# A change to a kernel

A Trainium2 kernel in raw Bass. Each change is traced through the code before it is run; then its result is given, and at the end why.

## The inputs

From the reference program:

~~~python
D_MODEL = 1024
BATCH = 1
SEQ = 512
DEPTH = 1
CHUNK = 64
N_META = 16
Q_BLOCK = 128
HEAD_DIM = 64
ROPE_DIM = HEAD_DIM // 4
ROPE_THETA = 500000.0
SB_HEADS = 8
DSA_HEADS = 8
KV_LATENT = 128
NOPE_DIM = HEAD_DIM - ROPE_DIM
IDX_HEADS = 8
IDX_DIM = 64
TOPK_MAX = 256
N_GROUPS = 4
EXP_PER_GROUP = 8
N_EXPERTS = N_GROUPS * EXP_PER_GROUP
TOP_E = 2
D_EXPERT = 512
EXPERT_BLOCK = 128
NORM_EPS = 1e-6
SB_W = SB_HEADS * HEAD_DIM
DSA_W = DSA_HEADS * HEAD_DIM
SPLITS = (SB_W, SB_W, SB_W, DSA_W, KV_LATENT, ROPE_DIM, IDX_HEADS * IDX_DIM, IDX_DIM, IDX_HEADS, D_MODEL, D_MODEL)
IN_WIDTH = 3 * SB_W + DSA_W + KV_LATENT + ROPE_DIM + IDX_HEADS * IDX_DIM + IDX_DIM + IDX_HEADS + 2 * D_MODEL
D_MIX = D_MODEL
CONV_CH = D_MIX // 2
CONV_GROUPS = 8
CONV_K = 3
N_HEADS = 8
N_KV_HEADS = 2
ATTN_WIDTH = N_HEADS * HEAD_DIM
KV_WIDTH = N_KV_HEADS * HEAD_DIM
IN_WIDTH_2 = 3 * CONV_CH + ATTN_WIDTH + 2 * KV_WIDTH
WINDOW = 128
BLOCK = 128
N_BUCKETS = 32
MAX_DISTANCE = 128
def setup_inputs(seed=0):
    out = dict(first_inputs(seed))
    for name, value in second_inputs(seed + 1).items():
        if name != "x":
            out[name + "_2"] = value
    return out
def setup_inputs(seed=0):
    import zlib
    import numpy as np
    out = dict(_drawn_inputs(seed))
    spreads = {}
    factors = {'b_group': 2.943,
     'b_router': 2.982,
     'q_norm_g_2': 4.786,
     'k_norm_g_2': 4.656,
     'sinks_2': 200.0}
    for name, (base, spread) in spreads.items():
        noise = np.random.default_rng([zlib.crc32(name.encode()), seed]).standard_normal(out[name].shape)
        drawn = base * np.exp(spread * noise) if base else spread * noise
        out[name] = jnp.asarray(drawn.astype(out[name].dtype))
    for name, factor in factors.items():
        out[name] = (out[name] * factor).astype(out[name].dtype)
    return out
~~~

## The kernel

This version passes the check below. Parts that the changes do not touch are left out, as marked.

~~~python
import numpy as np
import concourse.bass as bass
from concourse import mybir
from concourse.alu_op_type import AluOpType as ALU
from contextlib import ExitStack
from functools import partial
F32 = mybir.dt.float32
F32R = mybir.dt.float32r
U32 = mybir.dt.uint32
I32 = mybir.dt.int32
F16 = mybir.dt.float16
ACT = mybir.ActivationFunctionType
# ... lines 13 to 20 left out
        self.sem, self.by, self.n, self.at, self.total = sem, by, 0, {}, None
# ... lines 22 to 40 left out
    def then_inc(self, sem, value):
        return self
# ... lines 43 to 47 left out
    def wait_ge(self, sem, value):
        if value > self.seen.get(id(sem), 0):
            self.seen[id(sem)] = value
            if not self.counting:
                self.eng.wait_ge(sem, value)
# ... lines 53 to 88 left out
ARENA = 53200
RING = 4096
O_TEMP = 16384
# ... lines 92 to 103 left out
class Stage:
    def __init__(self, counter, name, engines):
        has = engines.split()
        self.pe = counter(name + "_pe") if "pe" in has else None
        self.ac = counter(name + "_act") if "ac" in has else None
        self.dv = counter(name + "_dve") if "dv" in has else None
        self.po = counter(name + "_pool") if "po" in has else None
# ... lines 111 to 120 left out
def build(nc, A, ctx):
    with nc.sbuf_tensor("arena", [128, ARENA], F32) as AR:
# ... lines 123 to 131 left out
    def alias(off, words):
        if (off, words) not in names:
            with ExitStack() as before:
                if off:
                    before.enter_context(nc.sbuf_tensor(f"before_{off}_{words}", [128, off], F32))
                with nc.sbuf_tensor(f"rounded_{off}_{words}", [128, words], F32R) as r:
# ... lines 138 to 141 left out
    def at(off, n):
        return AR[:, off:off + n]
    def at3(off, a, b):
        return AR[:, off:off + a * b].rearrange("p (a b) -> p a b", a=a)
    def short(off, n):
        return AR[:, off:off + n // 2].bitcast(F16)
# ... lines 148 to 171 left out
    o = O_TEMP
# ... lines 173 to 194 left out
    SQ = at3(O_TEMP + 8 * TK, 8, TK)
# ... lines 196 to 210 left out
    d_index_rows, d_query_rows = dma_counter("index_rows"), dma_counter("query_rows")
# ... lines 212 to 214 left out
        sp.dma_start(out=at(off, src.shape[1] if len(src.shape) == 2 else 4096), in_=src).then_inc(*ring[slot](*name))
    FULL, XONLY = halves(TK), [(0, T)]
    def inputs_sp(sp):
        sp.dma_start(out=MT, in_=A["metaT"]).then_inc(*d_gain())
        sp.dma_start(out=VEC, in_=A["vec"]).then_inc(*d_gain())
# ... lines 220 to 222 left out
        sp.dma_start(out=at(0, 1024), in_=A["wp1"][0][:, 0:1024]).then_inc(*d_block())
        sp.dma_start(out=CST[:, 0:C_ONE], in_=A["cst"][:, 0:C_ONE]).then_inc(*d_in())
        sp.dma_start(out=CST[:, C_NEG:C_N], in_=A["cst"][:, C_NEG:C_N]).then_inc(*d_in())
        sp.dma_start(out=at(1024, 3072), in_=A["wp1"][0][:, 1024:4096]).then_inc(*ring[0]("wp1", 0))
        fetch(sp, 1, RING, A["wp1"][1], "wp1", 1)
        sp.dma_start(out=COS, in_=A["cos"]).then_inc(*d_tab())
        sp.dma_start(out=SIN, in_=A["sin"]).then_inc(*d_tab())
        sp.dma_start(out=WUK, in_=A["wukT"]).then_inc(*d_tab())
        sp.dma_start(out=WUV, in_=A["wuv"]).then_inc(*d_tab())
# ... lines 232 to 258 left out
    def norm1_dv(dv):
# ... lines 260 to 265 left out
        for k in range(8):
            dv.wait_ge(*N1.ac["upper", k])
            dv.scalar_tensor_tensor(u_part(k, 1), XT[:, k, :], gain(k), u_part(k, 0).bitcast(F32), ALU.mult, ALU.subtract).then_inc(
                *N1.dv("lower", k))
# ... lines 270 to 307 left out
    def proj_sp(sp):
        sp.wait_ge(*P.dv["split", 3])
        fetch(sp, 0, 0, A["wp1"][2], "wp1", 2)
        sp.wait_ge(*P.dv["split", 7])
        fetch(sp, 1, RING, A["wp1"][3], "wp1", 3)
        sp.wait_ge(*P.dv["split", 11])
# ... lines 314 to 317 left out
        sp.wait_ge(*P.dv["split", 15])
# ... lines 319 to 322 left out
        sp.wait_ge(*P.dv["split", 17])
# ... lines 324 to 330 left out
        sp.dma_start(out=KID[64:128, :], in_=KIX[0:64, :]).then_inc(*d_rot())
# ... lines 332 to 340 left out
    def split_upper(ac, i):
        raw, there = proj_raw(i)
        ac.wait_ge(*there)
        if i >= 3:
            ac.wait_ge(*P.pe["chunk", i - 3])
        ac.activation(parts(WSP1[i % 3], 8)[:, 0], raw, ACT.Copy).then_inc(*P.ac("split", i))
    def split_lower(dv, i):
        raw, there = proj_raw(i)
        v = parts(WSP1[i % 3], 8)
        dv.wait_ge(*there)
        dv.wait_ge(*P.ac["split", i])
        dv.tensor_tensor(v[:, 1], raw, v[:, 0].bitcast(F32), ALU.subtract).then_inc(*P.dv("split", i))
    def proj_pe(pe):
# ... lines 354 to 358 left out
        def project(j, b, hs, base):
            pe.wait_ge(*P.dv["split", j])
            claim(*range(b, b + len(hs)))
            w = parts(WSP1[j % 3], 8)
            for i, (a, n) in enumerate(hs):
                for k in range(8):
                    pe.wait_ge(*N1.dv["lower", k])
# ... lines 366 to 496 left out
            dv.tensor_tensor(t2, PS[:, b, :], si, ALU.mult).then_inc(*P.dv(name, "read"))
# ... lines 498 to 594 left out
    U_LO = [alias(O_TEMP + 2 * TK * y, 2 * TK)[:, :].rearrange("p (k t) -> p k t", k=2)[:, :, META:TK] for y in range(4)]
# ... lines 596 to 611 left out
    def gate_lower(po, i):
        for half in range(2):
            po.wait_ge(*D.ac["upper", i, half])
            po.tensor_tensor(gate_lo(i, half), gate_raw(i, half), GATE_HI[i % 3][half].bitcast(F32), ALU.subtract).then_inc(
                *D.po("lower", i, half))
# ... lines 617 to 693 left out
        ac.activation(e, e, ACT.Exp, scale=-1.0).then_inc(*S.ac())
        ac.wait_ge(*S.ac.now())
        ac.activation(e, e, ACT.Ln, bias=1.0).then_inc(*S.ac(*name))
# ... lines 697 to 742 left out
    def stick_dv(dv):
        for h in range(8):
# ... lines 745 to 752 left out
            if h in (1, 2, 3, 4):
                y = h - 1
                dv.wait_ge(*S.ac["u", y])
                dv.tensor_tensor(U_LO[y], UT[:, 2 * y:2 * y + 2, META:TK],
                                 U_HI[y].bitcast(F32), ALU.subtract).then_inc(*S.dv("u", y))
# ... lines 758 to 766 left out
        po.affine_select(out=x, in_=x, pattern=[[1, 128]], compare_op=ALU.is_gt, fill=0.0,
                         base=0, channel_multiplier=-1).then_inc(*S.po(*name))
# ... lines 769 to 781 left out
    OLAT = at3(O_TEMP + 8 * TK, 8, T)
    YB = QI
    o_va = O_TEMP + 8 * TK + 4 * TK + 4 * T
# ... lines 785 to 805 left out
        sp.dma_start(out=XT[:, :, META:TK], in_=A["xT"].rearrange("(k p) t -> p k t", p=128)).then_inc(*d_x2())
        wait_all(sp, D)
    def sparse_pe(pe):
# ... lines 809 to 814 left out
        def gate():
# ... lines 816 to 818 left out
            for k in range(8):
                pe.wait_ge(*D.po["lower", i, k // 4])
# ... lines 821 to 826 left out
        def index(n):
            nk, np_, w = keys_of(n)
            for j in range(4):
                for i in range(np_):
                    for x in range(2):
                        p0, b = 64 * x, 2 * x + i
                        claim(b)
                        ins = pe.matmul(PS[:, b, 0:w], QI[p0:p0 + 64, j, 128 * n:128 * n + 128],
                                        (KID if x else KIX)[p0:p0 + 64, i * w:i * w + w], True, True)
                        if i == np_ - 1:
                            ins.then_inc(*D.pe("index", n, 2 * j + x))
                        bank[b] = D.ac["index", n, 2 * j + x]
# ... lines 839 to 869 left out
        index(0)
        gate()
        gate()
        for n in range(4):
            if n < 3:
                index(n + 1)
# ... lines 876 to 889 left out
    def sparse_ac(ac):
# ... lines 891 to 898 left out
        def index(n):
            nk, np_, w = keys_of(n)
            for h in range(8):
                b = 2 * (h % 2)
                if n or h > 1:
                    ac.wait_ge(*(D.dv["score", n, h - 2] if h > 1 else D.dv["score", n - 1, h + 6]))
                ac.wait_ge(*D.pe["index", n, h])
                ac.activation(RS[h % 2][:, 0:nk].rearrange("p (a b) -> p a b", a=np_), PS[:, b:b + np_, 0:w], ACT.Relu).then_inc(
                    *D.ac("index", n, h))
        gate_upper(ac, 1)
        index(0)
# ... lines 910 to 912 left out
        before = None
        for n in range(4):
            nk, _, _ = keys_of(n)
            if n < 3:
                index(n + 1)
# ... lines 918 to 945 left out
    def sparse_dv(dv):
# ... lines 947 to 949 left out
        def scores(n):
            sc = SCM[n % 2]
            for h in range(8):
                dv.wait_ge(*D.ac["index", n, h])
# ... lines 954 to 981 left out
        before = None
# ... lines 983 to 1016 left out
    def sparse_po(po):
        made = [1]
        def lower(count):
# ... lines 1020 to 1023 left out
        lower(16)
        wait_all(po, D)
    U = Stage(counter, "up", "pe ac dv")
    o = O_TEMP + 8 * TK
    ZT = [at3(o + 1024 * i, 2, T) for i in range(2)]; o += 2048
    YR = [[alias(x + 2048 * i, 2048) for i in range(2)] for x in (O_TEMP, o)]; o += 4096
# ... lines 1030 to 1032 left out
    assert o_qi + 4 * T + 4096 <= O_TEMP + 21904
# ... lines 1034 to 1045 left out
    def rows_lower(dv, x, i):
        v = parts(YR[x][i], 2)
        dv.wait_ge(*U.ac["y", x, i])
        dv.tensor_tensor(v[:, 1], Y2[x][:, 2 * i:2 * i + 2, :], v[:, 0].bitcast(F32), ALU.subtract).then_inc(*U.dv("y", x, i))
    def split_up(ac, i):
        raw, there, kk = up_raw(i)
        ac.wait_ge(*there)
# ... lines 1053 to 1055 left out
    def split_rest(dv, i):
        raw, there, kk = up_raw(i)
        v = parts(WSPU[i % 4], kk)
        dv.wait_ge(*there)
        dv.wait_ge(*U.ac["w", i])
        dv.tensor_tensor(v[:, 1], raw, v[:, 0].bitcast(F32), ALU.subtract).then_inc(*U.dv("w", i))
# ... lines 1062 to 1064 left out
        sp.dma_start(out=WGR[:, :, 0:36], in_=A["wgr"].rearrange("p (k e) -> p k e", k=8)).then_inc(*d_rt())
        sp.dma_start(out=BGR, in_=A["bgr"]).then_inc(*d_rt())
        sp.dma_start(out=SNK, in_=A["snk"]).then_inc(*d_rt())
        sp.dma_start(out=RB8[0:32, :], in_=A["relb"]).then_inc(*d_rt())
        sp.dma_start(out=HOT[0:32, :], in_=A["hot"]).then_inc(*d_rt())
        sp.dma_start(out=GFF, in_=A["gffn"]).then_inc(*d_rt())
# ... lines 1071 to 1144 left out
    def up_dv(dv):
# ... lines 1146 to 1152 left out
        for m in range(4):
# ... lines 1154 to 1167 left out
            dv.tensor_tensor(v[:, 1], ZT[m % 2], v[:, 0].bitcast(F32), ALU.subtract).then_inc(*U.dv("zr", m))
# ... lines 1169 to 1181 left out
    o = O_TEMP + 2 * RING
# ... lines 1183 to 1238 left out
    PLACES = [(5, O_TEMP + RING), (4, O_TEMP), (1, RING), (7, o_free), (0, 0), (2, 2 * RING), (3, 3 * RING), (6, o_w2x), (8, o_utok)]
# ... lines 1240 to 1245 left out
        sp.dma_start(out=at(off, 4096), in_=A[MATS[i % 3]][i // 3].rearrange(ROWS_IN[i % 3], p=128)).then_inc(
            *ring[s]("expert", i))
# ... lines 1248 to 1268 left out
    def route_pe(pe):
# ... lines 1270 to 1296 left out
        ins.then_inc(*R.pe("index"))
# ... lines 1298 to 1325 left out
    def route_dv(dv):
# ... lines 1327 to 1388 left out
        dv.tensor_tensor(XD, XP, XD, ALU.subtract).then_inc(*R.dv())
# ... lines 1390 to 1405 left out
        dv.tensor_tensor(RBASE, rows, RTM, ALU.subtract).then_inc(*R.dv())
# ... lines 1407 to 1414 left out
        dv.wait_ge(*R.pe["index"])
# ... lines 1416 to 1422 left out
        for i in range(2):
            dv.tensor_copy(XI[64 * i:64 * i + 64, :].bitcast(U32), FILL[64 * i:64 * i + 64, i:32:2]).then_inc(
                *(R.dv("index") if i else R.dv()))
# ... lines 1426 to 1428 left out
        dv.tensor_copy(YI.bitcast(U32), FILL[:, NS:2 * NS]).then_inc(*R.dv("y index"))
# ... lines 1430 to 1433 left out
        dv.tensor_tensor(GF, EV[:, :, 1], EV[:, :, 0], ALU.subtract).then_inc(*R.dv("gap"))
# ... lines 1435 to 1453 left out
        po.indirect_dma_start(out=XR[g % 2], out_offset=None, in_=xu,
                              in_offset=bass.IndirectOffsetOnAxis(ap=XI[:, g:g + 1].bitcast(U32), axis=0),
                              bounds_check=T - 1, oob_is_err=False).then_inc(*d_x[g % 2]("x", g))
    def store_y(po, s, x, inc):
        po.indirect_dma_start(out=yb, out_offset=bass.IndirectOffsetOnAxis(ap=YI[:, s:s + 1].bitcast(U32), axis=0),
                              in_=YS[x], in_offset=None, bounds_check=4 * T + 127, oob_is_err=False).then_inc(*inc)
    def route_po(po):
# ... lines 1461 to 1466 left out
        po.wait_ge(*R.dv["index"])
# ... lines 1468 to 1748 left out
        sp.dma_start(out=rs, in_=RSC).then_inc(*d_bias("rs"))
# ... lines 1750 to 1759 left out
    o = O_TEMP
# ... lines 1761 to 1770 left out
    assert o >= O_TEMP + 16384
    BI = at3(o, 8, 256); o += 2048
    RSC = AR[0:8, o:o + 384]; o += 384
# ... lines 1774 to 1842 left out
    def final_dv(dv, ahead):
        def own():
            dv.wait_ge(*FN.dv.now())
        def rest(k):
            v = parts(HNR[k // 2], 2)
            dv.wait_ge(*F.ac["hn", k])
            dv.scalar_tensor_tensor(v[:, 1, k % 2, :], HNF[:, k, :], MOD[:, k:k + 1], v[:, 0, k % 2, :].bitcast(F32),
                                    ALU.add, ALU.subtract).then_inc(*F.dv("hn", k))
# ... lines 1851 to 1891 left out
    def splits_ac(ac):
        made = [0]
        def ahead(j):
            while made[0] < min(j, 26):
                i = made[0]
                made[0] += 1
                raw, there = mix_raw(i)
                ac.wait_ge(*there)
# ... lines 1900 to 1903 left out
    def splits_dv(dv):
        made = [0]
        def ahead(j):
            while made[0] < min(j, 26):
                i = made[0]
                made[0] += 1
                raw, there = mix_raw(i)
                v = parts(WSPF[i % 4], 8)
                dv.wait_ge(*there)
                dv.wait_ge(*F.ac["w", i])
                dv.tensor_tensor(v[:, 1], raw, v[:, 0].bitcast(F32), ALU.subtract).then_inc(*F.dv("w", i))
# ... lines 1915 to 1920 left out
    def mix_pe(pe):
        final_pe(pe)
        before = [None] * 8
# ... lines 1924 to 1926 left out
        def product(j, b, ks, rows, there):
            w = parts(WSPF[j % 4], 8)
            for k in ks:
                pe.wait_ge(*there(k))
# ... lines 1931 to 2041 left out
        def there(k):
            return F.dv["conv split", k // 2] if k < 4 else F.dv["y split", 3]
        def begin(i):
# ... lines 2045 to 2047 left out
            product(18 + i, b, (0, 1), rows, there)
        before[4:6] = [F.dv["uc", 3], F.dv["yc", 3]]
        before[3] = F.dv["score", 3]
# ... lines 2051 to 2058 left out
        before[0], before[1], before[2], before[6] = F.dv["mean", 3], F.dv["normed", 3], F.dv["normed", 3], F.ac["y square", 3]
        for i in range(8):
# ... lines 2061 to 2066 left out
            for k in ks:
                pe.wait_ge(*there(k))
# ... lines 2069 to 2077 left out
    def mix_ac(ac):
# ... lines 2079 to 2123 left out
        def normed(r):
            ac.wait_ge(*F.dv["normed", r])
            for y in range(2):
                ac.activation(parts(YZ[y], 2)[:, 0, :, 128 * r:128 * r + 128], YT2[:, 2 * y:2 * y + 2, 128 * r:128 * r + 128],
                              ACT.Copy).then_inc(*F.ac("y split", r, y))
        def conv_split(i):
# ... lines 2130 to 2134 left out
            ac.activation(parts(HCR[i], 2)[:, 0], YC[:, 2 * i:2 * i + 2, :], ACT.Copy).then_inc(*F.ac("conv split", i))
# ... lines 2136 to 2172 left out
    def mix_dv(dv):
# ... lines 2174 to 2239 left out
        def split(r):
            for y in range(2):
                v = parts(YZ[y], 2)[:, :, :, 128 * r:128 * r + 128]
                dv.wait_ge(*F.ac["y split", r, y])
                dv.tensor_tensor(v[:, 1], YT2[:, 2 * y:2 * y + 2, 128 * r:128 * r + 128], v[:, 0].bitcast(F32),
                                 ALU.subtract).then_inc(*(F.dv("y split", r) if y else F.dv()))
        def conv_split(i):
            v = parts(HCR[i], 2)
            dv.wait_ge(*F.ac["conv split", i])
            dv.tensor_tensor(v[:, 1], YC[:, 2 * i:2 * i + 2, :], v[:, 0].bitcast(F32), ALU.subtract).then_inc(
                *F.dv("conv split", i))
        dv.wait_ge(*d_bias.end())
        for i in range(12):
# ... lines 2253 to 2278 left out
            if i in SCALES:
                split(SCALES[i])
# ... lines 2281 to 2288 left out
        split(2)
        means(3)
        normed(3)
        split(3)
# ... lines 2293 to 2304 left out
    KEYS = at3(O_TEMP + 1536, 16, 128)
    xs = nc.dram_tensor("xs", [128, 8, 512], F32, kind="Internal").ap()
    hs = nc.dram_tensor("hs", [128, 8, 512], F32, kind="Internal").ap()
    DT, SMALL_T = 320, 64
    gd = nc.dram_tensor("gd", [128, 32, DT, 4], F32, kind="Internal").ap()
    o = O_TEMP + 1536
# ... lines 2311 to 2315 left out
    assert o <= 2 * O_TEMP
    o = 2 * O_TEMP
# ... lines 2318 to 2363 left out
    PARTS16 = short(OW + 4640, 2 * DT).rearrange("p (s t) -> p s t", s=2)
# ... lines 2365 to 2368 left out
    FH = [alias(O_TEMP + 9216 + 1024 * k, 1024) for k in range(5)] + [alias(O_EQ + 1024 * k, 1024) for k in range(3)]
    WQH = [alias(O_TEMP, 1024), alias(O_EQ + 3072, 1024)]
    o = O_TEMP + 9216 + 5 * 1024
    FU = [o, 0, 2048, 2 * RING, 2 * RING + 2048, RING, RING + 2048, 0]
    assert o + 2048 <= 2 * O_TEMP
    FUH = [alias(x, 1024) for x in FU]
    FUL = [alias(x + 1024, 1024) for x in FU]
    FP = [at(3 * RING + DT * i, DT) for i in range(8)]
# ... lines 2377 to 2379 left out
    def query_rows(k):
        return FH[k][:, :].rearrange("p (s t) -> p s t", s=2)
# ... lines 2382 to 2399 left out
        sp.dma_start(out=KEYS, in_=A["keysT"]).then_inc(*d_keys())
# ... lines 2401 to 2403 left out
        sp.dma_start(out=xs, in_=X).then_inc(*d_xs("xs"))
        sp.dma_start(out=hs, in_=H2).then_inc(*d_xs("hs"))
# ... lines 2406 to 2413 left out
    def keys_pe(pe):
# ... lines 2415 to 2427 left out
        for c in range(16):
# ... lines 2429 to 2433 left out
            for k in range(8):
                pe.wait_ge(*Y.ac["rows", k])
                pe.matmul(PS[:, f, :], w[0][:, k, :], query_rows(k)[:, 0, :], k == 0, False)
            pe.wait_ge(*Y.po["wq", c])
            for k in range(8):
                pe.matmul(PS[:, f, :], w[1][:, k, :], query_rows(k)[:, 0, :], False, False)
            for k in range(8):
                pe.wait_ge(*K.dv["rows", k])
                ins = pe.matmul(PS[:, f, :], w[0][:, k, :], query_rows(k)[:, 1, :], False, k == 7)
# ... lines 2443 to 2446 left out
        for u in range(8):
            pe.wait_ge(*Y.po["lower", u])
# ... lines 2449 to 2453 left out
            for k in range(8):
                hv = query_rows(k)[:, :, 0:DT]
                for i, (x, y) in enumerate(THREE):
                    ins = pe.matmul(PS[:, u % 3, 0:DT], w[x][:, k, :], hv[:, y, :], k == 0 and i == 0, k == 7 and i == 2)
# ... lines 2458 to 2460 left out
    def out_first(ac, u):
        ac.wait_ge(*Y.pe["product", u])
        ac.activation(FP[u], PS[:, u % 3, 0:DT], ACT.Gelu_apprx_tanh).then_inc(*Y.ac("out", u))
    def keys_ac(ac):
# ... lines 2465 to 2480 left out
        for k in range(8):
            ac.wait_ge(*N3.dv["out", k])
            ac.activation(query_rows(k)[:, 0], H2[:, k, :], ACT.Identity, bias=MOD[:, 24 + k:25 + k]).then_inc(*Y.ac("rows", k))
# ... lines 2484 to 2526 left out
    def keys_dv(dv):
# ... lines 2528 to 2559 left out
        for k in range(8):
            dv.wait_ge(*Y.ac["rows", k])
            dv.scalar_tensor_tensor(query_rows(k)[:, 1], H2[:, k, :], MOD[:, 24 + k:25 + k], query_rows(k)[:, 0].bitcast(F32),
                                    ALU.add, ALU.subtract).then_inc(*K.dv("rows", k))
# ... lines 2564 to 2575 left out
        dv.tensor_copy(SF, SI.bitcast(U32)).then_inc(*K.dv("index"))
        wait_all(dv, K)
    def keys_po(po):
        def query_rest(c):
            po.wait_ge(*Y.ac["wq", c])
            po.tensor_tensor(query_lower(c)[:, :], query_raw(c), WQH[c % 2][:, :].bitcast(F32), ALU.subtract).then_inc(
                *Y.po("wq", c))
        def first_rest(u):
            po.wait_ge(*Y.ac["upper", u])
            po.tensor_tensor(FUL[u][:, :], at(FU[u] + 1024, 1024), FUH[u][:, :].bitcast(F32), ALU.subtract).then_inc(
                *Y.po("lower", u))
# ... lines 2587 to 2596 left out
            if c in FIRST_SPLIT:
                first_rest(FIRST_SPLIT[c])
        sums(6)
        first_rest(5)
        first_rest(6)
        first_rest(7)
        wait_all(po, K)
        po.wait_ge(*d_xs["hs"])
    G = Stage(counter, "gather", "pe ac dv po")
    d_gd = [[dma_counter(f"gd{i}{j}") for j in range(4)] for i in range(2)]
    d_small = dma_counter("small")
    SPL = [alias(x, 2048) for x in (8192, 6144, 4096, 2048, 0)]
    FB = 3 * RING
    GG_W = 2 * DT + SMALL_T
    assert FB + 8 * DT <= FB + 3072 == 15360
    rows = [O_TEMP + 2048 + 1024 * i for i in range(6)] + [15360] + [O_TEMP, O_TEMP + 1024] + [FB + 1024 * i for i in range(3)]
    o = O_TEMP + 128 * SMALL_T
    assert rows[5] + 1024 == o
    H2R = at3(o, 8, DT)
    GSL = [o + 4 * DT * i for i in range(2)]; o += 8 * DT
    RAW = [o, o + 2048, 10240]; o += 4096
    G_FIRST = [o, o + 768]
    slots = [o]; o += GG_W
    W32 = [at3(o + 64 * i, 2, 32) for i in range(4)]; o += 256
    assert max(o, G_FIRST[1] + 768) <= 2 * O_TEMP
    o = 2 * O_TEMP
    HSR = [alias(o + 4 * DT * i, 4 * DT) for i in range(4)]; o += 16 * DT
    slots += [o, o + GG_W]; o += 2 * GG_W
    ZS, WT, BOTH = at(o, 128), at(o + 128, 64), at(o + 192, 64); o += 256
    Z2 = at(o, SMALL_T); o += SMALL_T
    slots += [o]; o += GG_W
    assert o <= O_IT
    GGR = [alias(x, GG_W) for x in slots]
    o = OW
    GE = [at(o + DT * i, DT) for i in range(3)]; o += 3 * DT
    H2T = at(o, 1024); o += 1024
    H2T2 = at(o, 1024); o += 1024
    QUARTER_OF = [0, 0, 1, 1, 2, 2, 3, 3, 0, 0, 0, 0, 0, 0]
    ROWS_OF = [at(x, 1024) for x in [o, o + 1024] + rows]
    H2S = at3(FB + 8 * DT, 8, 512 - DT)
    assert FB + 8 * DT + 8 * (512 - DT) == O_TEMP
    assert o + 2048 <= 52624
    LEAD = 2
    QUADS_OF = (32, 32, 16)
# ... lines 2641 to 2647 stand in the diff
        n = max(n for n in CHOICE if CHOICE[n] <= q4)
        return n, q4 - CHOICE[n]
    def tile_of(q4):
        return min(q4 // 32, 2)
    def g_of(x):
        o = 0 if x % 2 else O_TEMP
        return AR[:, o:o + 8192].rearrange("p (a t r) -> p a t r", a=32, r=4)
    def hs_parts(y):
        return HSR[y][:, :].rearrange("p (s k t) -> p s k t", s=2, k=2)
    OCTS = QUADS // 2
# ... lines 2658 to 2664 stand in the diff
    def of_oct(o8):
        m = tile_of(2 * o8)
        t0 = 8 * o8 - 128 * m
        return m, turned16(m)[:, :, t0:t0 + 8].rearrange("p s (g t) -> p s g t", g=4)
    PARTS = ((0, 0), (0, 4), (1, 0), (1, 4))
    IPARTS = ((0, 0), (0, 8), (1, 0), (1, 8))
    def own_of(n, s, i):
        return SF[:, n].rearrange("p (h s) i -> p s i h", s=2)[:, s, i:i + 8].unsqueeze(3).to_broadcast([128, 8, 8, 16])
    def own_indices(s, h):
        v = SF3.rearrange("p (h s) k -> p h s k", s=2)
        return v[:, h:h + 4, s, :].unsqueeze(2).to_broadcast([128, 4, 16, 16])
    def gather_pe(pe):
        def codes(n, part):
            s, i0 = IPARTS[part]
            pe.wait_ge(*G.ac["identity"])
            if n and part == 0:
                pe.wait_ge(*G.dv["eq", n, 1, 8])
            pe.wait_ge(*(G.po if n else G.dv)["own", n, s, i0])
            for i in range(i0, i0 + 8):
                ins = pe.matmul(codes_of(n)[:, 128 * s:128 * s + 128], ID16, EQ[n > 0][s][:, i, :], i == 0, i == 15)
            if part == 3:
                ins.then_inc(*G.pe("codes", n))
        def turn(n):
            pe.wait_ge(*G.ac["codes", n])
            pe.wait_ge(*G.dv["split"])
            if n == 2:
                pe.wait_ge(*G.dv["number", n])
            if n:
                pe.wait_ge(*G.dv["it", n - 1])
            for s in range(4):
                ins = pe.transpose(turned16(n)[:, s, :], (IAB16 + [x[:, 128 * n:128 * n + 128] for x in WHL])[s], ID16)
            if n == 2:
                ins = pe.transpose(PS[:, 7, 384:512], NUMF, IDENT)
            ins.then_inc(*G.pe("turn", n))
        for part in range(4):
            codes(0, part)
        turn(0)
        pe.wait_ge(*Y.ac["out", 7])
        for m in range(3):
            for x4 in range(QUADS_OF[m]):
                q4 = FIRST[m] + x4
                o8, b = q4 // 2, q4 % 6
                i = o8 % NB
                pe.wait_ge(*G.dv["hot", o8])
                pe.wait_ge(*G.po["hot", o8])
                pe.wait_ge(*G.ac["hot", o8])
                if q4 > 5:
                    pe.wait_ge(*G.ac["g", q4 - 6])
                for x in range(4):
                    t = 4 * (q4 % 2) + x
                    for part in (UPW, LOW):
                        ins = pe.matmul(PS[:, b, 128 * x:128 * x + 128], EQS[i][:, 1, t // 2, :, t % 2], part[i][:, t // 2, :, t % 2], part is UPW, part is LOW)
                ins.then_inc(*G.pe("g", q4))
                n, step = chosen_in(q4)
                if step in SUM:
                    codes(n, SUM.index(step))
                if step == TURN:
                    turn(n)
    def gather_ac(ac):
        def own():
            for s, i in IPARTS:
                ac.activation(OWN[s][:, i:i + 8].rearrange("p i (h k) -> p i h k", h=8), own_of(0, s, i), ACT.Copy).then_inc(
                    *G.ac("own", 0, s, i))
        def codes(n):
            ac.wait_ge(*G.pe["codes", n])
            ac.activation(short(OW + 5024, 256), codes_of(n), ACT.Copy).then_inc(*G.ac("codes", n))
        def exps(n):
            if n == 0:
                ac.wait_ge(*G.dv["px"])
                ac.activation(PX, PX, ACT.Exp).then_inc(*G.ac("px"))
            elif n == 2:
                ac.wait_ge(*G.dv["pxs"])
                ac.activation(PXS, PXS, ACT.Exp).then_inc(*G.ac("pxs"))
        def weighted(o8):
            i = o8 % NB
            ac.wait_ge(*G.dv["first8", o8])
            low = low_by_scalar(o8)
            for x in range(2):
                ac.activation(UPW[i][:, 3, :, x], EQS[i][:, 0, 3, :, x], ACT.Copy, scale=WSC[:, 0, o8, x:x + 1]).then_inc(
                    *(G.ac("hot", o8) if x and not low else G.ac()))
            for x in range(low):
                ac.activation(LOW[i][:, 3, :, x], EQS[i][:, 0, 3, :, x], ACT.Copy, scale=WSC[:, 1, o8, x:x + 1]).then_inc(
# ... lines 2747 to 2752 stand in the diff
        for m in range(3):
            for x4 in range(QUADS_OF[m]):
                q4 = FIRST[m] + x4
                if q4 % 2 == 0 and q4 // 2 + LEAD < OCTS:
                    weighted(q4 // 2 + LEAD)
                x, y4 = q4 // 16, q4 % 16
                if x > 1 and y4 == 0:
                    for q in range(4):
                        ac.wait_ge(*d_gd[x % 2][q]["g", x - 2])
                ac.wait_ge(*G.pe["g", q4])
                ac.activation(g_of(x)[:, :, 4 * y4:4 * y4 + 4, :], PS[:, q4 % 6, :].rearrange("p (x a r) -> p a x r", x=4, r=4),
                              ACT.Copy, scale=1.0 / ONE16).then_inc(*G.ac("g", q4))
                if q4 == EARLY_SPLIT:
                    split_act(ac, 0)
                n, step = chosen_in(q4)
                if step == EXPS:
                    exps(n)
# ... lines 2770 to 2779 stand in the diff
        def own():
            dv.wait_ge(*G.dv.now())
        def pairs(n, *those):
            for s, i in those:
                eq, mine = EQ[n > 0][s][:, i:i + 8, :], OWN[s][:, i:i + 8, :]
                own()
                dv.wait_ge(*G.ac["identity"])
                if n:
                    dv.tensor_tensor(eq, PH[s][:, 128 * n:128 * n + 128].unsqueeze(1).to_broadcast([128, 8, 128]), io[:, i:i + 8].unsqueeze(2).to_broadcast([128, 8, 128]),
                                     ALU.is_equal).then_inc(*G.dv("eq", n, s, i))
                else:
                    dv.tensor_tensor(eq.rearrange("p i (b a) -> p i b a", a=8),
                                     PH[s][:, 0:128].rearrange("p (b a) -> p b a", a=8).unsqueeze(1).to_broadcast([128, 8, 16, 8]),
                                     IOR[:, i:i + 8].unsqueeze(2).to_broadcast([128, 8, 16, 8]), ALU.is_equal).then_inc(*G.dv())
                    dv.wait_ge(*G.ac["own", n, s, i])
                    own()
                    dv.tensor_tensor(eq, eq, mine, ALU.mult).then_inc(*G.dv("own", n, s, i))
        def places():
            best = TV[:, 0:3].rearrange("p n h k -> p (n h) k")
            ti = TI[:, 0:3].rearrange("p n h k -> p (n h k)").bitcast(U32)
            first, second = PH
            own()
            dv.tensor_tensor(PX, best, best[:, :, 0:1].to_broadcast([128, 24, 16]), ALU.subtract).then_inc(*G.dv("px"))
            dv.tensor_scalar(EIGHTHS, ti, 3, None, ALU.logical_shift_right).then_inc(*G.dv())
            dv.tensor_scalar(QUARTERS, ti, 2, None, ALU.logical_shift_right).then_inc(*G.dv())
            dv.tensor_copy(RANK, ti).then_inc(*G.dv())
            own()
            dv.tensor_copy(first, EIGHTHS).then_inc(*G.dv())
            dv.tensor_copy(second, QUARTERS).then_inc(*G.dv())
            own()
            dv.tensor_scalar(first, first, -1.0, 0.0, ALU.add, ALU.max).then_inc(*G.dv())
            own()
            dv.scalar_tensor_tensor(first, second, -6.0, first, ALU.add, ALU.max).then_inc(*G.dv())
            own()
            dv.scalar_tensor_tensor(first, RANK, -48.0, first, ALU.add, ALU.max).then_inc(*G.dv())
            own()
            dv.tensor_scalar(second, first, 8.0, 8.0, ALU.mult, ALU.add).then_inc(*G.dv())
            dv.tensor_scalar(CAP_AT, first, 4.0, 24.0, ALU.mult, ALU.add).then_inc(*G.dv())
            own()
            dv.scalar_tensor_tensor(second, first, 16.0, second, ALU.mult, ALU.min).then_inc(*G.dv())
            dv.scalar_tensor_tensor(CAP_AT, first, 48.0, CAP_AT, ALU.add, ALU.min).then_inc(*G.dv())
            own()
            dv.tensor_tensor(second, second, CAP_AT, ALU.min).then_inc(*G.dv())
            own()
            dv.tensor_tensor(second, RANK, second, ALU.subtract).then_inc(*G.dv())
        def weights():
# ... lines 2826 to 2836 left out
            dv.scalar_tensor_tensor(WHL[1], flat, ONE16, WHL[0], ALU.mult, ALU.subtract).then_inc(*G.dv("split"))
# ... lines 2838 to 2847 left out
        def last_tile():
            own()
            dv.tensor_tensor(PXS.rearrange("p (h k) -> p h k", h=8), TV[:, 3], TV[:, 3, :, 0:1].to_broadcast([128, 8, 16]),
                             ALU.subtract).then_inc(*G.dv("pxs"))
            dv.tensor_copy(SF3, SF[:, 3]).then_inc(*G.dv())
        def number():
            dv.wait_ge(*G.ac["codes", 2])
            dv.scalar_tensor_tensor(NUMF, IAB16[0], 128.0, IAB16[1], ALU.mult, ALU.add).then_inc(*G.dv("number", 2))
            own()
            dv.tensor_copy(NUM2.bitcast(U32), NUMF).then_inc(*G.dv("idx", 2))
        def equal(o8):
            i, (m, there) = o8 % NB, of_oct(o8)
            dv.wait_ge(*G.dv["it", m])
            if o8 >= NB:
                dv.wait_ge(*G.pe["g", 2 * (o8 - NB) + 1])
            for s in range(2):
                dv.tensor_tensor(EQS[i][:, s], IO2.rearrange("p (a t) -> p a t", t=2).unsqueeze(1).to_broadcast([128, 4, 128, 2]),
                                 there[:, s].unsqueeze(2).to_broadcast([128, 4, 128, 2]), ALU.is_equal).then_inc(
                    *(G.dv("eq8", o8) if s else G.dv("first8", o8)))
        def weighted(o8):
            i, (m, there) = o8 % NB, of_oct(o8)
            dv.wait_ge(*G.dv["first8", o8])
            dv.tensor_tensor(UPW[i][:, 0:3], EQS[i][:, 0, 0:3], there[:, 2, 0:3].unsqueeze(2).to_broadcast([128, 3, 128, 2]),
                             ALU.mult).then_inc(*G.dv("hot", o8))
        dv.wait_ge(*K.ac["s", 14])
        dv.tensor_copy(io, IO[:, 0:16]).then_inc(*G.dv())
        dv.wait_ge(*G.ac["identity"])
        places()
        pairs(0, *IPARTS)
        weights()
        turned_in(0)
        equal(0)
        equal(1)
        weighted(0)
        for m in range(3):
            for x4 in range(QUADS_OF[m]):
                q4 = FIRST[m] + x4
                o8 = q4 // 2 + LEAD
                if q4 % 2 == 0 and o8 < OCTS:
                    equal(o8)
                if q4 % 2 == 0 and o8 <= OCTS:
                    weighted(o8 - 1)
                n, step = chosen_in(q4)
                if (n, step) == (2, 0):
                    last_tile()
                if step in PICK:
                    pairs(n, IPARTS[PICK.index(step)])
                if (n, step) == (2, NUMBER):
# ... lines 2896 to 2910 stand in the diff
            eq = EQ[1][s][:, i:i + 8].rearrange("p i (h k) -> p i h k", h=8)
            po.tensor_tensor(eq, eq, own_of(n, s, i), ALU.mult).then_inc(*G.po("own", n, s, i))
        def weighted(o8):
            i, w = o8 % NB, 4 - low_by_scalar(o8) // 2
            po.wait_ge(*G.dv["first8", o8])
            po.tensor_tensor(LOW[i][:, 0:w], EQS[i][:, 0, 0:w],
                             PARTS16[:, 1, 8 * o8:8 * o8 + 2 * w].rearrange("p (g t) -> p g t", t=2).unsqueeze(2).to_broadcast([128, w, 128, 2]),
                             ALU.mult).then_inc(*G.po("hot", o8))
        for o8 in range(LEAD):
            weighted(o8)
        for m in range(3):
            for x4 in range(QUADS_OF[m]):
                q4 = FIRST[m] + x4
                if q4 % 2 == 0 and q4 // 2 + LEAD < OCTS:
                    weighted(q4 // 2 + LEAD)
# ... lines 2926 to 2931 stand in the diff
    AHEAD = 3
    UNITS = dense_units()
    LOOP, TAIL = UNITS[:-3], (125, 126, 127)
    assert tuple(UNITS[-3:]) == tuple(("v", x) for x in TAIL)
    FEW, REST, ROUNDS = SMALL_T, 128, 32
    DOTS, FEW_DOTS, SUMS = {}, {}, {}
    for k in range(FEW):
        FEW_DOTS.setdefault(3 + 52 * k // FEW, []).append(k)
    for k in range(REST):
        DOTS.setdefault(57 + 88 * k // REST, []).append(k)
        SUMS.setdefault(148 + 92 * k // REST, []).append(k)
    WEIGHTS = {56: "few", 146: "rest"}
    ROUND = {63 + 175 * r // 31: r for r in range(ROUNDS)}
    FOLD = {240: "few", 244: "rest"}
    ROWS_IN_TURN = []
    for j in range(len(UNITS)):
        ROWS_IN_TURN += [("few dot", k, 0) for k in FEW_DOTS.get(j, [])]
        ROWS_IN_TURN += [("dot", k, 0) for k in DOTS.get(j, [])]
        ROWS_IN_TURN += [("sum", k, 0) for k in SUMS.get(j, [])]
        if j in ROUND:
            ROWS_IN_TURN += [("round", ROUND[j], c) for c in range(2)]
    ROW_NO = {x: i for i, x in enumerate(ROWS_IN_TURN)}
    def unit(kind, x):
        return UNITS.index((kind, x))
    def rows_of(*x):
        i = ROW_NO[x]
        return ROWS_OF[i % len(ROWS_OF)], d_rows[i % len(ROWS_OF)]["row", i]
    def raw_piece(sp, c):
        sp.dma_start(out=at(RAW[c % 3], 2048), in_=A["uv"][c]).then_inc(*ring[c % 3]("raw", c))
    def g_piece(sp, p):
        sp.dma_start(out=at(GSL[p % 2], 4 * DT), in_=gd[:, p].rearrange("p t r -> p (t r)")).then_inc(*ring[3 + p % 2]("g", p))
    def g_slice(x):
        return at(GSL[(x // 4) % 2], 4 * DT).rearrange("p (t r) -> p t r", r=4)[:, :, x % 4]
    TURNED_ROWS = [at(O_TEMP + 2048 + 1024 * i, 1024) for i in range(3)]
    def dense_sp(sp):
        def write(x, q):
# ... lines 2968 to 2973 stand in the diff
        sp.dma_start(out=H2S, in_=hs[:, :, DT:512]).then_inc(*d_hrest("rest"))
        for x in range(3):
            sp.wait_ge(*G.ac["g", 16 * x + 15])
            for q in range(4):
                write(x, q)
        sp.wait_ge(*G.dv["px2"])
        sp.wait_ge(*G.dv["idx", 2])
        for c in range(2):
            sp.dma_start(out=PXS2[64 * c:64 * c + 64, :], in_=PX2[64:128, 64 * c:64 * c + 64]).then_inc(*d_small())
            sp.dma_start(out=IDX2[64 * c:64 * c + 64, :], in_=NUM2[64:128, 64 * c:64 * c + 64]).then_inc(*d_small())
        sp.wait_ge(*d_gd[1][0]["g", 1])
        sp.wait_ge(*d_gd[0][0]["g", 2])
        for p in range(2):
            sp.dma_start(out=at3(G_FIRST[p], 192, 4), in_=gd[:, p, 0:192, :]).then_inc(*ring[3 + p]("g", p))
        sp.wait_ge(*G.ac["g", 63])
        for q in (3, 2, 1, 0):
            write(3, q)
        wait_all(sp, G)
        write(4, 0)
        def piece(c):
            sp.wait_ge(*E.dv["split", 2 * (c - 3) + 1])
            if c >= 8 and c % 4 == 0 and c < 124 - 3:
                p = c // 4 + 1
                kind, x = UNITS[2 * c - 4]
                assert (kind, x) == ("u", 4 * p)
                if p > 3:
                    sp.wait_ge(*E.dv["weighted", 4 * p - 5])
                sp.wait_ge(*d_gd[0][p // 8]["g", 4])
                g_piece(sp, p)
            raw_piece(sp, c)
        sp.wait_ge(*d_gd[1][0]["g", 3])
        sp.wait_ge(*d_gd[0][0]["g", 4])
        g_piece(sp, 2)
        piece(3)
        write(4, 1)
        piece(4)
        write(4, 2)
        piece(5)
        write(4, 3)
        for c in range(6, len(UNITS) // 2):
            if c == 40:
                sp.wait_ge(*E.dv["idx", 3])
                sp.dma_start(out=X, in_=xs).then_inc(*d_xl("x"))
            piece(c)
# ... lines 3018 to 3020 left out
        sp.dma_start(out=out[:, :, DT:T], in_=X[:, :, DT:T]).then_inc(*d_out())
        for n in (0, 2, 1):
            t0, t1 = 128 * n, min(128 * n + 128, DT)
# ... lines 3024 to 3027 left out
    def gated(x):
        return at(FB + DT * x, DT) if x < 8 else GE[x % 3]
    def gg_of(x):
        return GGR[x % 4][:, 0:2 * DT].rearrange("p (s t) -> p s t", s=2)
# ... lines 3032 to 3060 left out
    def dense_pe(pe):
# ... lines 3062 to 3079 left out
                if name == "few":
                    for p in (0, 64):
                        ins = pe.matmul(PS[p:p + 64, 6 + k // 4, c:c + 128], H2S[:, k, 0:FEW], IDENT, True, True)
                else:
                    ins = pe.transpose(PS[:, 6 + k // 4, c:c + 128], H2S[:, k, FEW:FEW + 128], IDENT)
            ins.then_inc(*E.pe("few rows" if name == "few" else "rows"))
        def few_weights():
            pe.wait_ge(*E.dv["w", "few"])
            for c in range(2):
                p = 64 * c
                ins = pe.matmul(PS[p:p + 64, 6, 0:64], Z2[p:p + 64, :], IDENT[p:p + 64, p:p + 64], True, True)
            ins.then_inc(*E.pe("wt"))
        def fold_few():
            pe.wait_ge(*E.ac["few sum"])
            for k in range(4):
                ins = pe.transpose(PS[:, 6, 128 * k:128 * k + 128], H2T2[:, 128 * k:128 * k + 128], IDENT)
            ins.then_inc(*E.pe("fold", "few"))
        def fold_rest():
            pe.wait_ge(*E.dv["sum", REST - 1])
            pe.wait_ge(*E.dv["fold", "few", 7])
            pe.wait_ge(*E.ac["gelu", 127])
            for k in range(8):
                ins = pe.transpose(PS[:, 6 + k // 4, 128 * (k % 4):128 * (k % 4) + 128], H2T[:, 128 * k:128 * k + 128], IDENT)
            ins.then_inc(*E.pe("fold", "rest"))
        def sums_of(j, x, n):
            gg, v = gg_of(x), SPL[j % 5][:, :].rearrange("p (s d) -> p s d", s=2)
            if n < 2:
                for i, (y, z) in enumerate(THREE):
                    for half in range(2):
                        ins = pe.matmul(PS[:, 2 * n + half, :], gg[:, z, 128 * n:128 * n + 128], v[:, y, 512 * half:512 * half + 512],
                                        x == 0 and i == 0, x == 127 and i == 2)
                return ins
            for half in range(2):
                ins = pe.matmul(PS[:, 4 + half, :], GGR[x % 4][:, 576:704], v[:, 0, 512 * half:512 * half + 512], x == 0, False)
            for half in range(2):
                ins = pe.matmul(PS[0:64, 4 + half, :], gg[:, 0, 256:DT], v[:, 1, 512 * half:512 * half + 512], False, x == 127)
            return ins
        def turn(n):
            pe.wait_ge(*E.ac["turned", n])
            pe.wait_ge(*E.dv["turned", n])
            for k in range(8):
                rows = TURNED_ROWS[n][:, 128 * k:128 * k + 128]
                if n < 2:
                    ins = pe.transpose(PS[:, 2 * n + k // 4, 128 * (k % 4):128 * (k % 4) + 128], rows, IDENT)
# ... lines 3124 to 3131 stand in the diff
            if j == 1:
                pe.wait_ge(*G.ac["g", QUADS - 2])
            if j == 2:
                rows_of_hidden("few")
            elif j == 4:
                rows_of_hidden("rest")
            if x > 8 and kind == "u":
                pe.wait_ge(*(E.ac["gelu", x - 1] if x > 9 else E.ac["rows"]))
            if kind == "u":
                w = SPL[j % 5][:, :].rearrange("p (s k b) -> p s k b", s=2, k=8)
                for k in range(8):
                    hv = hs_parts(k // 2)[:, :, k % 2, :]
                    for i, (y, z) in enumerate(THREE):
                        ins = pe.matmul(PS[:, 7, 0:DT], w[:, y, k, :], hv[:, z, :], k == 0 and i == 0, k == 7 and i == 2)
            else:
                pe.wait_ge(*E.dv["gg", x])
                sums_of(j, x, 1)
                ins = sums_of(j, x, 2)
                ins = sums_of(j, x, 0)
            ins.then_inc(*E.pe("done", j))
            if WEIGHTS.get(j - 2) == "few":
                few_weights()
            if j in ROUND:
                gather_round(ROUND[j])
            if j in FOLD:
                (fold_rest if FOLD[j] == "rest" else fold_few)()
        for n in (0, 2, 1):
            for x in TAIL:
                pe.wait_ge(*E.dv["split", unit("v", x)])
                pe.wait_ge(*E.dv["gg", x])
                ins = sums_of(unit("v", x), x, n)
            ins.then_inc(*E.pe("tile", n))
            if n == 2:
                turn(0)
        turn(2)
        turn(1)
    def split_act(ac, j):
        if j >= 5:
            ac.wait_ge(*E.pe["done", j - 5])
        elif j:
            ac.wait_ge(*d_gd[1][4 - j]["g", 3])
        if j == 4:
            ac.wait_ge(*E.dv["weighted", 7])
        ac.wait_ge(*ring[(j // 2) % 3]["raw", j // 2])
        ac.activation(SPL[j % 5][:, 0:1024], at(RAW[(j // 2) % 3] + 1024 * (j % 2), 1024), ACT.Copy).then_inc(*E.ac("split", j))
    def dense_ac(ac):
        def split(j):
            split_act(ac, j)
        def upper(x, e):
# ... lines 3181 to 3184 left out
            ac.activation(GGR[x % 4][:, 2 * DT:GG_W], e[:, 256:DT], ACT.Copy).then_inc(*E.ac("gg", x))
        split(1)
        split(2)
        for x in range(4):
            upper(x, gated(x))
        for j, (kind, x) in enumerate(UNITS):
            if j + AHEAD < len(UNITS):
                split(j + AHEAD)
# ... lines 3193 to 3198 left out
            if kind == "u":
# ... lines 3200 to 3203 left out
                ac.activation(e, PS[:, 7, 0:DT], ACT.Gelu_apprx_tanh).then_inc(*E.ac("gelu", x))
# ... lines 3205 to 3218 left out
    def dense_dv(dv):
        def split(j):
            s = SPL[j % 5]
            dv.wait_ge(*E.ac["split", j])
            if j == 4:
                dv.wait_ge(*E.dv["weighted", 7])
            dv.tensor_tensor(s[:, 1024:2048], at(RAW[(j // 2) % 3] + 1024 * (j % 2), 1024), s[:, 0:1024].bitcast(F32),
                             ALU.subtract).then_inc(*E.dv("split", j))
# ... lines 3227 to 3231 left out
        def product(x):
            e, p = at(FB + DT * x, DT), x // 4
# ... lines 3234 to 3238 left out
        def product_end(x):
            e, p = at(FB + DT * x, DT), x // 4
            dv.tensor_tensor(e[:, 256:DT], e[:, 256:DT], g_of(4)[:, p, :, x % 4], ALU.mult).then_inc(*E.dv("weighted", x))
        def lower(x, e):
            gg = gg_of(x)
            dv.wait_ge(*E.ac["gg", x])
            dv.tensor_tensor(gg[:, 1, :], e, gg[:, 0, :].bitcast(F32), ALU.subtract).then_inc(*E.dv("gg", x))
        def choice():
# ... lines 3247 to 3278 left out
            dv.tensor_tensor(PI[1], PI[2], PI[1], ALU.subtract).then_inc(*E.dv())
# ... lines 3280 to 3308 left out
        split(1)
        lower(0, gated(0))
        product_end(2)
        product_end(3)
        lower(1, gated(1))
        split(2)
        for x in range(4, 8):
            if x < 6:
                lower(x - 2, gated(x - 2))
# ... lines 3318 to 3320 left out
        for j, (kind, x) in enumerate(UNITS):
            if j + AHEAD < len(UNITS):
                split(j + AHEAD)
# ... lines 3324 to 3327 left out
            elif kind == "v" and x < 124:
                if x == 4:
                    weigh(8)
                lower(x + 4, gated(x + 4))
            for k in FEW_DOTS.get(j, []):
                row, there = rows_of("few dot", k, 0)
                dv.wait_ge(*E.ac["few rows"])
                dv.wait_ge(*there)
                dv.tensor_tensor_reduce(row, row, H2T2, 1.0, 0.0, ALU.mult, ALU.add, Z2[:, k:k + 1]).then_inc(*E.dv("few dot", k))
            for k in DOTS.get(j, []):
                row, there = rows_of("dot", k, 0)
                dv.wait_ge(*E.ac["rows"])
                dv.wait_ge(*there)
                dv.tensor_tensor_reduce(row, row, H2T, 1.0, 0.0, ALU.mult, ALU.add, ZS[:, k:k + 1]).then_inc(*E.dv("dot", k))
            for k in SUMS.get(j, []):
                row, there = rows_of("sum", k, 0)
                dv.wait_ge(*there)
# ... lines 3345 to 3369 left out
            if j in FOLD:
# ... lines 3371 to 3373 left out
                for k in range(8):
                    c = 128 * (k % 4)
                    src = PS[:, 6, c + 64 * (k // 4):c + 64 * (k // 4) + 64] if few else PS[:, 6 + k // 4, c:c + 128]
                    dst = X[:, k, DT:DT + FEW] if few else X[:, k, DT + FEW:T]
# ... lines 3378 to 3382 left out
        def folded(n):
            dv.wait_ge(*E.pe["turned", n])
            for k in range(8):
                if n == 2:
                    src, dst = PS[:, 4, 64 * k:64 * k + 64], X[:, k, 256:DT]
# ... lines 3388 to 3525 left out
~~~

## The check

Each version is built for the chip and then run in the instruction-level simulator with its race detector on. The run must end, and the outputs must be finite and agree with the reference within bounds. A version can fail by a data race, a semaphore race, a deadlock, NaN or inf, wrong values, a read of memory that it has not written, or a refusal by the build. The simulator fills memory that was never written with NaN and refuses most reads of bytes that still belong to an earlier tile.

## Change 1, to the kernel above

~~~diff
--- before.py
+++ after.py
@@ -2641,7 +2641,7 @@
     FIRST = (0, 32, 64, 80)
     QUADS = 80
     CHOICE = {1: 0, 2: 32}
-    EARLY_SPLIT, H_AT = 14, (22, 26, 50, 55)
+    EARLY_SPLIT, H_AT = 14, {50: 2, 55: 3}
     EXPS, PICK, SUM, CODES, TURN = 0, (9, 10, 11, 12), (13, 14, 15, 16), 17, 20
     NUMBER, THERE = 19, 22
     def chosen_in(q4):
@@ -2658,7 +2658,7 @@
     def codes_of(n):
         return PS[:, 6, 128:384] if n == 1 else PS[:, 7, 0:256]
     def low_by_scalar(o8):
-        return 2 if o8 % 2 else 0
+        return 2 if o8 % 4 else 0
     def turned16(n):
         there = PS[:, 6, 256:512] if n == 1 else PS[:, 7, 0:256]
         return there.bitcast(F16).rearrange("p (s t) -> p s t", s=4)
@@ -2747,6 +2747,9 @@
                     *(G.ac("hot", o8) if x else G.ac()))
         own()
         exps(0)
+        for k in range(4):
+            ac.activation(hs_parts(k // 2)[:, :, k % 2, :], query_rows(k)[:, :, 0:DT].bitcast(F32), ACT.Copy).then_inc(
+                *(G.ac("h", k // 2) if k % 2 else G.ac()))
         codes(0)
         for o8 in range(LEAD):
             weighted(o8)
@@ -2770,10 +2773,9 @@
                 if step == CODES:
                     codes(n)
                 if q4 in H_AT:
-                    y = H_AT.index(q4)
+                    y = H_AT[q4]
                     ac.wait_ge(*d_hl["h"])
-                    if y > 1:
-                        ac.wait_ge(*G.pe["codes", 2])
+                    ac.wait_ge(*G.pe["codes", 2])
                     ac.activation(hs_parts(y)[:, 0], H2R[:, 2 * y:2 * y + 2, :], ACT.Copy).then_inc(*G.ac("h", y))
     def gather_dv(dv):
         io = PS[:, 6, 0:16]
@@ -2896,15 +2898,6 @@
                     number()
                 if step == THERE:
                     turned_in(n)
-                if q4 - 4 in H_AT:
-                    y = H_AT.index(q4 - 4)
-                    hv = hs_parts(y)
-                    dv.wait_ge(*G.ac["h", y])
-                    dv.tensor_tensor(hv[:, 1], H2R[:, 2 * y:2 * y + 2, :], hv[:, 0].bitcast(F32), ALU.subtract).then_inc(*G.dv("h", y))
-                if q4 == EARLY_SPLIT + 4:
-                    dv.wait_ge(*E.ac["split", 0])
-                    dv.tensor_tensor(SPL[0][:, 1024:2048], at(RAW[0], 1024), SPL[0][:, 0:1024].bitcast(F32), ALU.subtract).then_inc(
-                        *G.dv("lower"))
     def gather_po(po):
         def pick(n, s, i):
             po.wait_ge(*G.dv["eq", n, s, i])
@@ -2926,6 +2919,15 @@
                 n, step = chosen_in(q4)
                 if step in PICK:
                     pick(n, *IPARTS[PICK.index(step)])
+                if q4 - 1 in H_AT:
+                    y = H_AT[q4 - 1]
+                    hv = hs_parts(y)
+                    po.wait_ge(*G.ac["h", y])
+                    po.tensor_tensor(hv[:, 1], H2R[:, 2 * y:2 * y + 2, :], hv[:, 0].bitcast(F32), ALU.subtract).then_inc(*G.po("h", y))
+                if q4 == EARLY_SPLIT + 2:
+                    po.wait_ge(*E.ac["split", 0])
+                    po.tensor_tensor(SPL[0][:, 1024:2048], at(RAW[0], 1024), SPL[0][:, 0:1024].bitcast(F32), ALU.subtract).then_inc(
+                        *G.po("split"))
     E = Stage(counter, "dense", "pe ac dv")
     d_out = dma_counter("out")
     d_rows = [dma_counter(f"rows{i}") for i in range(len(ROWS_OF))]
@@ -2968,6 +2970,7 @@
             a0 = 2 if x > 2 and q == 0 else 8 * q
             sp.dma_start(out=gd[:, a0:8 * q + 8, 64 * x:64 * x + 64, :], in_=g_of(x)[:, a0:8 * q + 8]).then_inc(*d_gd[x % 2][q]("g", x))
         sp.wait_ge(*Y.pe["product", 7])
+        sp.wait_ge(*G.ac["h", 1])
         sp.dma_start(out=H2R, in_=hs[:, :, 0:DT]).then_inc(*d_hl("h"))
         for c in range(3):
             raw_piece(sp, c)
@@ -3124,8 +3127,8 @@
                 else:
                     ins = pe.matmul(PS[:, 4, 64 * k:64 * k + 64], rows, BOTH, True, True)
             ins.then_inc(*E.pe("turned", n))
-        pe.wait_ge(*G.dv["h", 3])
-        pe.wait_ge(*G.dv["lower"])
+        pe.wait_ge(*G.po["h", 3])
+        pe.wait_ge(*G.po["split"])
         for j, (kind, x) in enumerate(LOOP):
             if j:
                 pe.wait_ge(*E.dv["split", j])
~~~

### Trace

1. The hunks in order.
 - `H_AT` becomes `{50: 2, 55: 3}`.
 - `low_by_scalar` gives 2 unless o8 % 4 == 0. It touches the ACT and Pool shares of `LOW[i][:, 3]`.
 - ACT gains four copies from `query_rows(0..3)` to `HSR[0]` and `HSR[1]`, with names `G.ac["h", 0]` and `["h", 1]`.
 - The late ACT copies keep y = 2 and 3 and always wait for `G.pe["codes", 2]`.
 - The DVE loses the lower halves of `h` and of `SPL[0]`.
 - Pool gains the lower halves of y = 2, 3 and of `SPL[0]`, as `G.po["h", y]` and `G.po["split"]`.
 - SP waits for `G.ac["h", 1]` before loading `H2R`.
 - PE waits for `G.po["h", 3]` and `G.po["split"]`.

2. Addresses. O_TEMP is 16384 and DT is 320. `FH[0..3]` sit at 25600, 26624, 27648 and 28672, and end at 29696. `H2R` starts at 24576 and ends at 27136. `RAW[0]` is 27136 to 29184 and `RAW[1]` is 29184 to 31232. `HSR[0]` is 32768 to 34048, `HSR[1]` to 35328, `HSR[2]` to 36608, `HSR[3]` to 37888.

3. Can the `H2R` load or the raw pieces overwrite `FH[0..3]` before the copies read them? `H2R` covers FH[0] and half of FH[1]; RAW[0] and RAW[1] cover the rest. SP runs `sp.wait_ge(*G.ac["h", 1])` before the `H2R` DMA, and the three `raw_piece` calls come after it on the same queue. The name ("h", 1) is made at k = 3, the last copy. That closes it. `g_of(0)` ends at 24576, below FH[0].

4. Are both halves of `query_rows(k)` written before the read? The upper half is written by ACT under `Y.ac("rows", k)`, the lower by the DVE under `K.dv("rows", k)`, after a wait on the former. `keys_dv` ends with `wait_all(dv, K)`. `exps(0)` makes ACT wait for `G.dv["px"]`, issued after that on the DVE. So px implies both halves have landed, with no reliance on queue order. PE's products only read FH.

5. Are the values the same? The old path rounds `H2R`, loaded from `hs`, and subtracts. The first eight units multiply by `query_rows(k)[:, :, 0:DT]`, and the remaining units by `hs_parts`, so in the passing code both hold one hidden tensor. Splitting by s, `query_rows` is [upper, lower] with t in 0..319. The destination `hs_parts(k // 2)[:, :, k % 2, :]` is [128, 2, 320]: s matches s. k = 0, 1 fill y = 0 and k = 2, 3 fill y = 1. Both parts were rounded to F32R on their first write, so copying does not change their meaning. The source bitcast is 4 bytes to 4 bytes.

6. Is `HSR[0..1]` free this early? The old writes came at q4 = 22 and 26, after `codes(0)`, and waited on `d_hl`. The new ones come before ACT's `codes(0)`, while the DVE may still be in `pairs(0)` writing `EQ[0]` and reading `OWN`. What lies at 32768 to 35328 is set in lines 2318 to 2363, left out. The old y = 0, 1 had no wait on `codes` 2, so this part is not tied to `EQ[1]` by that guard; y = 2, 3 are. Whether `EQ[0]`, `OWN` or `H2` lies there cannot be read. The step stays open as the main risk.

7. The early copies precede `codes(0)` on ACT. `turn(0)` on PE waits for `G.ac["codes", 0]`, a later value of the same counter as the copies, and `equal(0)` waits for `G.dv["it", 0]`. Provided the unseen `turned_in` waits for PE's turn, as its name suggests, the EQS writes follow the copies.

8. `low_by_scalar`, by hand. At o8 = 0: low 0, Pool w = 4, ACT increments ("hot", 0) after the second UPW copy. At o8 = 2, formerly low 0: low 2, Pool w = 4 - 1 = 3, so Pool writes groups 0 to 2 and ACT writes `LOW[i][:, 3, :, 0]` and `[.., 1]`, then makes ("hot", 2) with `if x`. At o8 = 39: 39 % 4 = 3, low 2. Every group has one writer, and PE waits for all three "hot" names. ACT now reads `WSC[:, 1, o8, x]` at o8 = 2, 6 and so on, which it did not read before. WSC's fill is in left-out lines; `WSC[:, 0, o8, ...]` was already read for every o8, and the index is plain o8. A fill that skips even octs of part 1 is not indicated.

9. Reuse of LOW by ACT: `weighted(o8)` waits for `G.dv["first8", o8]`, and `equal(o8)` waits for `G.pe["g", 2 * (o8 - NB) + 1]`, so PE has left the slot.

10. Pool's split at q4 = 16 waits for `E.ac["split", 0]`, made by ACT at q4 = 14 after g 14. Can this deadlock? PE's g 14 needs hot 7, which Pool issued at q4 = 10. Raw piece 0 needs SP past `G.ac["h", 1]`, which needs only the px chain. At q4 = 16 Pool has already queued weighted(10). It closes without a cycle. RAW[0] has landed because ACT waited on its ring.

11. Pool's y = 2 at q4 = 51 waits for ACT's copy at 50. That needs `codes` 2, whose PE parts run at q4 = 45 to 48 with Pool picks at 41 to 44. Hot 25 for g 50 was queued by Pool at 46. For y = 3, Pool waits at 56 and ACT copies at 55, needing hot 27 from Pool at 50. No cycle. The `H2R` arrival is carried through ACT's `d_hl["h"]`.

12. Legality of the moved subtracts: all operands are SBUF, fp32 in and F32R out, as in Pool's `first_rest`. The Trainium skill's GPSIMD page bars PSUM and requires a wait where one core reads another core's bytes; here each partition stays with its core and the producers are waited for. The slower rate that page gives affects only time.

13. Are the removed names still waited on? The printed waits on `G.dv["h", 3]` and `G.dv["lower"]` both change in the diff. PE's wait on `G.po["h", 3]` implies ACT's h 3, hence h 0 and h 1 on the same ACT counter. `RAW[0]` is refilled by piece 3 only after `wait_all(sp, G)`, which includes Pool. `g_piece` over `H2R` also follows that wait. These lifetimes hold.

14. Weighing. All printed orders close. The riskiest new access is the early write to `HSR[0..1]`, where an unseen overlap would give a race. The nearest risky read, FH against the DMAs, is closed by `sp.wait_ge(*G.ac["h", 1])`. No printed line shows a fault, so a pass is the forecast.

Verdict before the run: it passes the check (chance of passing: 71 in 100).

### Result

The version passed the check. It also gave the right result on a Trainium2 chip.

## Why change 1 passed

A near version read memory that it had not written, or went out of bounds:

~~~text
RuntimeError: Attempt to read data for sbuf tensor arena (id: 6) accessed memory that's potentially conflicting with
  - rounded_25600_1024 (line 137, 
~~~

From that version to this one:

~~~diff
--- before.py
+++ after.py
@@ -2748,8 +2748,7 @@
         own()
         exps(0)
-        for y in range(2):
-            for s in range(2):
-                there = AR[:, O_TEMP + 9216 + 2048 * y:O_TEMP + 9216 + 2048 * y + 2048].rearrange("p (k s t) -> p k s t", k=2, s=2)
-                ac.activation(hs_parts(y)[:, s], there[:, :, s, 0:DT], ACT.Copy).then_inc(*(G.ac("h", y) if s else G.ac()))
+        for k in range(4):
+            ac.activation(hs_parts(k // 2)[:, :, k % 2, :], query_rows(k)[:, :, 0:DT].bitcast(F32), ACT.Copy).then_inc(
+                *(G.ac("h", k // 2) if k % 2 else G.ac()))
         codes(0)
         for o8 in range(LEAD):
~~~

The most delicate new access is the early copy on the Scalar engine from `query_rows(k)` into `hs_parts`. It must read the bytes under the tensor that wrote them, and before SP loads over them.

The near version read the same words as `AR[:, O_TEMP + 9216 + 2048 * y:...]`. That start is 16384 + 9216 = 25600, so its y = 0 slice covers `FH[0]`, `alias(O_TEMP + 9216, 1024)`. The message says a read of `arena` conflicts with `rounded_25600_1024`, which is that alias's tensor name. The rule comes from the message: bytes that still belong to the rounded tensor may not be read through `arena`. The pair printed is arena and `FH[0]`; the rest of the message is cut off.

The passing lines read `query_rows(k)[:, :, 0:DT].bitcast(F32)`. This is `FH[k]` itself, the view through which `K.dv("rows", k)` and `Y.ac("rows", k)` were written.

The values are ready because `keys_dv` ends in `wait_all(dv, K)`, and `exps(0)` waits for `G.dv["px"]`, which the Vector engine issues later. They stay intact because `sp.wait_ge(*G.ac["h", 1])` stands before the `H2R` load (24576 to 27136) and the raw pieces, which overwrite `FH[0..3]` (25600 to 29696). A version without that wait was not run.

The trace in hindsight. Steps 3 and 4 decided it: the SP wait protects `FH[0..3]` from the later loads, and `px` implies both halves have landed. Step 5 noted that the source is a bitcast of `query_rows`, but no step asked whether reading under the rounded tensor's own name mattered, which is what the near version got wrong.

Step 6 left open whether `HSR[0..1]` overlaps something live, because the layout from 32768 on is left out. The pass shows no such race was found in the simulator, and the right result on the chip agrees. Step 7 assumed that the unprinted `turned_in` waits for PE, and step 8 assumed how `WSC` is filled; the passing run supports both without printing them.

To carry over. When a copy is moved to read a buffer that was written through an aliased, rounded tensor, check that it reads through that same alias rather than the arena beneath it, and that every later load over those bytes waits for the last copy.
